# A change to a kernel

A Trainium2 kernel in raw Bass for eight cores. Each change is traced through the code before it is run; then its result is given, and at the end why.

## The inputs

From the reference program:

~~~python
D_MODEL = 1024
BATCH = 1
SEQ = 4096
DEPTH = 1
GRID_W = 64
CTX_LEN = 256
D_MIX = D_MODEL
D_A = D_MIX // 2
D_B = D_MIX - D_A
CHUNK = 128
SGU_GROUPS = 4
SGU_CH = D_A // SGU_GROUPS
NA_HEAD_DIM = 64
NA_HEADS = D_B // NA_HEAD_DIM
WIN_R = 8
WIN_C = 16
D_IN = 3 * D_A + 4 * D_B
BRANCH_WIDTHS = (D_A, D_A, D_A, D_B, D_B, D_B, D_B)
SPLIT_POINTS = tuple(int(s) for s in np.cumsum(BRANCH_WIDTHS)[:-1])
KV_START = 3 * D_A + D_B
KV_END = 3 * D_A + 3 * D_B
EPS = 1e-6
NEG_INF = -1e30
kernel_name = "hybrid_sgu_natten_prefix_block"
_drawn_inputs = setup_inputs
def setup_inputs(seed: int = 0) -> dict:
    key = jax.random.key(seed)
    ks = jax.random.split(key, 16)
    f32 = jnp.float32
    nrm = lambda k, shape: jax.random.normal(k, shape, dtype=f32)
    return {
        "x": nrm(ks[0], (BATCH, SEQ, D_MODEL)),
        "c": nrm(ks[1], (BATCH, D_MODEL)),
        "ctx": nrm(ks[2], (BATCH, CTX_LEN, D_MODEL)),
        "c_ctx": nrm(ks[3], (D_MODEL,)),
        "w_ada": nrm(ks[4], (DEPTH, D_MODEL, 3 * D_MODEL)) * (0.5 * D_MODEL ** -0.5),
        "b_ada": nrm(ks[5], (DEPTH, 3 * D_MODEL)) * 0.02,
        "norm_g": 1.0 + 0.02 * nrm(ks[6], (DEPTH, D_MODEL)),
        "w_in": nrm(ks[7], (DEPTH, D_MODEL, D_IN)) * D_MODEL ** -0.5,
        "sgu_norm_g": 1.0 + 0.02 * nrm(ks[8], (DEPTH, D_A)),
        "w_spatial": nrm(ks[9], (DEPTH, SGU_GROUPS, CHUNK, CHUNK)) * CHUNK ** -0.5,
        "b_spatial": nrm(ks[10], (DEPTH, SGU_GROUPS, CHUNK)) * 0.02,
        "q_norm_g": 1.0 + 0.02 * nrm(ks[11], (DEPTH, NA_HEAD_DIM)),
        "k_norm_g": 1.0 + 0.02 * nrm(ks[12], (DEPTH, NA_HEAD_DIM)),
        "rpb": nrm(ks[13], (DEPTH, NA_HEADS, 2 * WIN_R - 1, 2 * WIN_C - 1)) * 0.02,
        "w_out": nrm(ks[14], (DEPTH, D_MIX, D_MODEL)) * D_MIX ** -0.5,
    }
def setup_inputs(seed=0):
    import zlib
    import numpy as np
    out = dict(_drawn_inputs(seed))
    spreads = {}
    factors = {'ctx': 5.773,
     'b_ada': 6.379,
     'norm_g': 8.0,
     'sgu_norm_g': 8.0,
     'b_spatial': 8.0,
     'q_norm_g': 8.0,
     'k_norm_g': 8.0,
     'rpb': 8.0}
    for name, (base, spread) in spreads.items():
        noise = np.random.default_rng([zlib.crc32(name.encode()), seed]).standard_normal(out[name].shape)
        drawn = base * np.exp(spread * noise) if base else spread * noise
        out[name] = __import__('jax').numpy.asarray(drawn.astype(out[name].dtype))
    for name, factor in factors.items():
        out[name] = (out[name] * factor).astype(out[name].dtype)
    return out
~~~

## The kernel

This version passes the check below. Parts that the changes do not touch are left out, as marked.

~~~python
from contextlib import ExitStack
import numpy as np
import concourse.bass as bass
from concourse import mybir
F32 = mybir.dt.float32
F32R = mybir.dt.float32r
ACT = mybir.ActivationFunctionType
ALU = mybir.AluOpType
AX = mybir.AxisListType
CORES = 8
P = 128
D = 1024
KT = D // P
SEQ, CTX = 4096, 256
DA = 512
# ... lines 16 to 25 left out
TILES = LT + CTX // P
# ... lines 27 to 41 left out
FIRST = OT
# ... lines 43 to 45 left out
LATE_WEIGHTS = 7
BRING = 4
PAIRS = 8 // 2
PRING = 4
SRING, AHEAD = 3, 3
V_STORES = 4
NKV, NIN, NW = 2 * KT, 7 * KT, 9 * KT
# ... lines 53 to 58 stand in the diff
FIRST_K, FIRST_V = (7, 5, 0, 1), (6, 2, 3)
COL_BANKS, TOK_BANKS = (0, 1, 2, 3), (4, 5, 6, 7)
B_SCORE = (2, 0)
B_PT, B_O = 4, (6, 7)
B_OUT = ((2, 3), (0, 1), (4, 5), (6, 7))
HALF = KT // 2
STEPS = [[(k, c) for c in range(4)] for k in range(HALF)] + [[(k, c) for k in range(HALF, KT)] for c in range(4)]
# ... lines 66 to 76 left out
def build_program(nc):
# ... lines 78 to 85 left out
    w_d = inp("weights", [NW, P, DA])
# ... lines 87 to 95 left out
    def sb(name, shape, dt=F32, stack=es):
        return stack.enter_context(nc.sbuf_tensor(name, shape, dt))
    def overlay(name, *stages):
        made, most = [], 0
        for stage in stages:
            with ExitStack() as here:
                made.append([sb(n, s, dt, here) for n, s, dt in stage])
            most = max(most, sum(int(np.prod(s[1:])) for _, s, _ in stage))
        sb(name, [P, most])
        return made
    def sem(name):
        return es.enter_context(nc.semaphore(name))
    ident = sb("ident", [P, P])
# ... lines 109 to 115 left out
    x_sumsq, x_meansq, x_rstd = (sb(n, [P, TILES]) for n in ("x_sumsq", "x_meansq", "x_rstd"))
    h_sumsq, h_meansq, h_rstd = (sb(n, [P, 2, H]) for n in ("h_sumsq", "h_meansq", "h_rstd"))
    v_sumsq, v_meansq, v_rstd = (sb(n, [P, OT, GROUPS]) for n in ("v_sumsq", "v_meansq", "v_rstd"))
    least, den, rden_col = sb("least", [P, SRING]), sb("den", [P, 2, H]), sb("rden_col", [P, H])
    bias, mask = [sb(f"bias{i}", [P, KEYS]) for i in range(BRING)], [sb(f"mask{i}", [P, LAT]) for i in range(2)]
    w_a = sb("w_a", [P, KT, 2, DA], F32R)
    raw = [sb(f"w_raw{i}", [P, DA]) for i in range(RAW)]
# ... lines 123 to 129 stand in the diff
    (w_b,), (q,), out_bufs = overlay(
        "at_queries", [("w_b", [P, KT, 2, DA], F32R)], [("q", [P, 2, H, NG, P], F32R)],
        [(f"x_res{i}", [P, D], F32) for i in range(OT)] + [(f"result{i}", [P, DA], F32) for i in range(4)])
    x_res, result = out_bufs[:OT], out_bufs[OT:]
    x_t, (sg_T,) = overlay("at_silu", [(f"x_t{i}", [P, D], F32) for i in range(2)],
                           [("silu_gT", [P, GROUPS, OWN], F32)])
    (cond_st, *mod_part), (qkn0, qkn1, _, squares), at_scores = overlay(
# ... lines 137 to 140 left out
    (normed_first, _, x_third, _, normed_second, _, x_fourth), streaming, spreading, gating, attending = overlay(
# ... lines 142 to 165 left out
    banks = es.enter_context(nc.psum_tensor("banks", [P, 8, DA], F32))
    bank_pairs = banks[:].rearrange("p b c -> p (b c)")
# ... lines 168 to 175 left out
    vwin_in = [[sem(f"v_win_in{i}_{j}") for j in range(LC)] for i in range(2)]
    bias_in = [sem(f"bias_in{i}") for i in range(BRING)]
    mask_in = [sem(f"mask_in{i}") for i in range(2)]
    xres_in, y_out = sem("x_res_in"), [sem(f"y_out{i}") for i in range(4)]
    ident_cleared, ident_ready, half_ready = sem("ident_cleared"), sem("ident_ready"), sem("half_ready")
    consts_ready, cond_tanhed, cond_cleared, cond_made, picked, pick_made = (
        sem(n) for n in ("consts_ready", "cond_tanhed", "cond_cleared", "cond_made", "picked", "pick_made"))
    mods_summed, mods_taken, mods_turned, cols_made = (
# ... lines 184 to 190 stand in the diff
    k_done, v_done, q_done = sem("k_done"), sem("v_done"), sem("q_done")
    squared, summed, meaned, rooted, qk_normed = (sem("qk_squared"), sem("qk_summed"), sem("qk_meaned"),
                                                  sem("qk_rooted"), sem("qk_normed"))
    turned, turned_hi, turned_split = sem("qk_turned"), sem("qk_turned_hi"), sem("qk_turned_split")
    v_copied, q_copied = sem("v_copied"), sem("q_copied")
    gb_done, gb_tanhed, gb_silued = sem("gb_done"), sem("gb_tanhed"), sem("gb_silued")
    va_done, va_gelued, va_squared, va_meaned, va_rooted, va_normed = (
# ... lines 198 to 204 left out
        sem(n) for n in ("gate_tanhed", "gate_cond_ready", "gate_used", "gate_summed",
                         "gate_spread", "gate_made"))
# ... lines 207 to 213 left out
    product, gated, result_ready = sem("product"), sem("gated"), sem("result_ready")
    def w_slot(n):
        if n < NKV:
            return (w_b if n % 2 else w_a)[:, n // 2]
        return w_a[:, n % KT]
    def x_place(t):
        return {2: x_third, 3: x_fourth}.get(t, x_t[t % 2])
# ... lines 221 to 233 stand in the diff
        if n in POOL_SPLITS:
            return w_split_pool, n - POOL_SPLITS.start + 1
        return w_split, n + 1 - (len(POOL_SPLITS) if n >= POOL_SPLITS.stop else 0)
    mod_places = banks[:, B_MOD, 2 * P:2 * P + 2], banks[:, B_MOD, 2 * P + 2:2 * P + 4]
    def h_seq(t, half):
        return KT + 2 * (t - FIRST) + half
    def h_parts(t, half):
        ks = slice(4 * half, 4 * half + 4)
        return s_hi[t % 2][:, ks], s_lo[t % 2][:, ks]
    def three_products(bank, left, right, first, last):
        nc.tensor.matmul(bank, left[0], right[0], start=first, stop=False)
        nc.tensor.matmul(bank, left[0], right[1], start=False, stop=False)
        return nc.tensor.matmul(bank, left[1], right[0], start=False, stop=last)
    def sides(parity):
        return (slice(0, DH), slice(DH, P))[::1 - 2 * parity]
    def key_places(t, parity):
# ... lines 250 to 252 left out
        return banks[rows, turn_bank(t)].rearrange("p (h c) -> p h c", h=H // 2), rows, hi, lo
    def query_piece(t, parity, row):
        rows, _ = sides(parity)
        groups, at = slice(t // 2 * 2, t // 2 * 2 + 2), slice(2 * (t % 2) + row, P, GR)
        src = banks[rows, TOK_BANKS[t]].rearrange("p (h r b c) -> p h r b c", h=H // 2, r=2, b=2)[:, :, row]
        return src, rows, *(q[rows, part, parity:H:2, groups, at] for part in range(2))
    def group_tokens(ap, g):
        rg, half = divmod(g, 2)
        rows = ap[:, :, rg * GR * GW:(rg + 1) * GR * GW].rearrange("p a (r c) -> p a r c", c=GW)
        return rows[:, :, :, half * HC:(half + 1) * HC]
    with es, nc.Block() as block:
        @block.sync
# ... lines 265 to 271 stand in the diff
            def load_columns(t):
                if t == FIRST:
                    sp.wait_ge(x_turned, 2)
                else:
                    sp.wait_ge(h_made, h_seq(t, 0))
                sp.dma_start(x_cols[:], x_cols_d[t - FIRST]).then_inc(columns_in, 16)
            def load_mod(j):
                if j >= 3:
                    sp.wait_ge(mods_summed, j - 2)
                sp.dma_start(w_mod[j % 3][:].rearrange("p k c -> p (k c)"), wmod_d[j]).then_inc(wmod_in[j % 3], 16)
# ... lines 282 to 285 left out
            def store_v(t):
                sp.wait_ge(v_copied, t + 1)
                for half in range(2):
                    for r in range(2):
                        at = r * GW + half * TPAD
                        sp.dma_start(v_d[half, SLOT_OF[t] + r], v_sb[t % 2][at:at + KC, :]).then_inc(v_out[t % 2], 16)
            sp.dma_start(cols[:], cols_d).then_inc(cols_in, 16)
# ... lines 293 to 304 stand in the diff
            load_x(FIRST + 2)
            load_columns(FIRST + 1)
            for t in range(LATE):
                store_v(t)
            for t in range(LATE, TILES):
                if FIRST + 1 < t + 2 < TILES:
                    load_columns(t + 2)
                if FIRST + 2 < t + 3 < TILES:
                    load_x(t + 3)
                if t < LT:
                    store_v(t)
                if t - LATE < NG:
                    g = t - LATE
# ... lines 318 to 324 stand in the diff
            sp.dma_start(sgu_bc[:], sgu_d.to_broadcast([P, DA])).then_inc(spatial_in, 16)
            for n in range(NKV, NKV + KT):
                load_w(n)
            sp.wait_ge(v_done, TILES)
            sp.dma_start(gate_cond[:], cond_d.to_broadcast([P, D])).then_inc(gate_cond_in, 16)
            for b in range(2):
                sp.wait_ge(v_out[b], V_STORES * 16 * LT // 2)
# ... lines 332 to 414 left out
        def _(pool):
            nc.gpsimd.memset(ident[:], 0.0).then_inc(ident_cleared, 1)
            nc.gpsimd.memset(minus_half[:], -0.5).then_inc(half_ready, 1)
            pool.wait_ge(ident_cleared, 1)
            nc.gpsimd.affine_select(out=ident[:], in_=ident[:], compare_op=ALU.not_equal, fill=1.0, base=0,
                                    pattern=[[-1, P]], channel_multiplier=1).then_inc(ident_ready, 1)
# ... lines 421 to 424 left out
            def root_x(t):
                pool.wait_ge(x_meaned, t + 1)
                nc.gpsimd.tensor_tensor(x_rstd[:, t:t + 1], x_meansq[:, t:t + 1], minus_half[:, 0:1],
                                        ALU.pow).then_inc(x_rooted, 1)
# ... lines 429 to 443 left out
            def split_w(n):
                pool.wait_ge(w_hi, n + 1)
                w = w_slot(n)
                nc.gpsimd.tensor_tensor(w[:, 1, :], raw[n % RAW][:], w[:, 0, :].bitcast(F32), ALU.subtract
                                        ).then_inc(w_split_pool, 1)
            for t in range(OT):
                root_heads(TILES + t)
            for n in POOL_SPLITS:
                split_w(n)
# ... lines 453 to 464 left out
            for c in range(GROUPS):
                pool.wait_ge(ga_silued, c + 1)
                pool.wait_ge(branch_used, GROUPS)
                nc.gpsimd.tensor_tensor(branch[c][:], branch[c][:], mixed[:, c, :], ALU.mult
# ... lines 469 to 472 left out
        def _(pe):
            def turn_x(t, half):
                if half == 0:
                    pe.wait_ge(*x_norm_count(t))
                if t == LATE:
                    pe.wait_ge(*taken(0, half))
                for k in range(4):
                    at = (4 * half + k) * P
                    last = nc.tensor.transpose(banks[:, B_X[t][half], k * P:(k + 1) * P],
                                               normed_place(t)[:, at:at + P], ident[:])
                last.then_inc(x_turned, 1)
            def spread_rstd(t):
                pe.wait_ge(x_rooted, t + 1)
                if t > FIRST:
                    pe.wait_ge(h_made, h_seq(t, 0))
                nc.tensor.transpose(banks[:, B_RSTD, 0:P], x_rstd[:, t:t + 1].to_broadcast([P, P]), ident[:]
                                    ).then_inc(rstd_spread, 1)
            def tile_product(t, bank, weights, k):
                rows = slice(t * P, (t + 1) * P) if t < OT else slice(0, P)
                left = ((act_hi, act_lo) if t < OT else (s_hi[t % 2], s_lo[t % 2]))
                return three_products(banks[:, bank], [a[:, k, rows] for a in left],
                                      [weights[:, k, 0, :], weights[:, k, 1, :]], k == 0, k == KT - 1)
            def turn_heads(i, bank):
                pe.wait_ge(qk_normed, i + 1)
                for k in range(H // 2):
                    at = slice(k * P, (k + 1) * P)
                    last = nc.tensor.transpose(banks[:, bank, at], qkn[i % 2][:, at], ident[:])
                last.then_inc(turned, 1)
            def turn_keys(t):
                if t < 2:
                    pe.wait_ge(v_copied, t + 2)
                elif t == 2:
                    pe.wait_ge(qk_normed, FIRST)
# ... lines 506 to 515 stand in the diff
                else:
                    pe.wait_ge(cols_made, j)
                pe.wait_ge(wmod_in[j % 3], 16 * (j // 3 + 1))
                for k in range(KT):
                    rows = slice(k % QUADS * (P // QUADS), (k % QUADS + 1) * (P // QUADS))
                    last = nc.tensor.matmul(banks[rows, B_MOD, 0:2 * P], cond_st[:, k, :], w_mod[j % 3][:, k, :],
                                            start=(k < QUADS), stop=(k >= KT - QUADS))
                last.then_inc(mods_summed, 1)
            def turn_mods(j):
                if j == 0:
                    pe.wait_ge(pick_made, 1)
                pe.wait_ge(mods_taken, j + 1)
                for s in range(2):
# ... lines 529 to 537 stand in the diff
                for weights, first_banks, done in ((w_a, FIRST_K, k_done), (w_b, FIRST_V, v_done)):
                    for t, bank in enumerate(first_banks):
# ... lines 540 to 547 stand in the diff
                pe.wait_ge(qk_normed, t - 1 if t >= FIRST + 2 else FIRST_K.index(k_bank(t)) + 1)
                for k in range(KT):
                    last = tile_product(t, k_bank(t), w_a, k)
                last.then_inc(k_done, 1)
                if key_turns(t, "k") is not None:
                    turn_keys(key_turns(t, "k"))
            def values(t):
# ... lines 555 to 558 left out
                for k in range(KT):
                    last = tile_product(t, v_bank(t), w_b, k)
                last.then_inc(v_done, 1)
                if key_turns(t, "v") is not None:
# ... lines 563 to 570 left out
            def block_of_products(n, block_banks, by_tokens, free, done, between=lambda step: None):
                for step, pairs in enumerate(STEPS):
                    for k, c in pairs:
# ... lines 574 to 582 left out
                        last = three_products(banks[:, block_banks[c]], left, right, k == 0, k == KT - 1)
# ... lines 584 to 606 left out
            def spread_gate():
                pe.wait_ge(gate_summed, 1)
                pe.wait_ge(ua_gelued, 2)
                for i in range(KT):
                    last = nc.tensor.transpose(bank_pairs[:, i * P:(i + 1) * P],
                                               gate_col[:, i:i + 1].to_broadcast([P, P]), ident[:])
                last.then_inc(gate_spread, 1)
            block_of_products(NKV + 2 * KT, TOK_BANKS, True, lambda t: pe.wait_ge(turned_split, TILES + t + 1), va_done)
            def mix(step):
# ... lines 616 to 618 left out
                for t in range(OT):
                    pe.wait_ge(va_normed, t + 1)
                    for g in range(GROUPS):
                        at = slice(g * P, (g + 1) * P)
                        last = nc.tensor.matmul(banks[:, TOK_BANKS[t], at], v_gate[:, t, at], ws_T[:, g, :],
# ... lines 624 to 647 left out
            def turn_probs(t):
# ... lines 649 to 654 left out
                for j, (first, n) in enumerate(CHUNKS):
                    at = B_PT * DA + j * P
                    last = nc.tensor.transpose(bank_pairs[0:n, at:at + P], scores[t % SRING][:, first:first + n], ident[:])
                last.then_inc(p_turned, 1)
            def sum_values(u):
# ... lines 660 to 670 left out
                for j, (_, n) in enumerate(CHUNKS):
                    if j < LC and pair == 0:
                        pe.wait_ge(vwin_in[g % 2][j], 16 * (g // 2 + 1))
                    for parity in range(2):
                        t, h = 2 * u + parity, 2 * pair + parity
                        v = v_win[g % 2][j][0:n, h * DH:(h + 1) * DH] if j < LC else v_ctx[:, j - LC, h * DH:(h + 1) * DH]
                        last = nc.tensor.matmul(banks[parity * DH:(parity + 1) * DH, B_O[g % 2], at], v,
                                                p_T[t % PRING][0:n, j, :], start=(j == 0), stop=(j == len(CHUNKS) - 1))
                last.then_inc(summed_v, 1)
            def turn_denominators(g):
# ... lines 681 to 685 left out
                for a in range(GROUPS):
                    at = slice(a * P, (a + 1) * P)
                    last = nc.tensor.transpose(banks[:, B_O[1 - g % 2], at], rden[:, at], ident[:])
                last.then_inc(recip_turned, 1)
            def out_products(i, half, second):
                rows = slice(i * P, (i + 1) * P)
                n0 = NIN + second * KT + half * (KT // 2)
                for j in range(KT // 2):
# ... lines 694 to 697 left out
                    last = three_products(banks[:, B_OUT[i][half]], (act_hi[:, k, rows], act_lo[:, k, rows]),
# ... lines 699 to 742 left out
        def _(act):
            def round_w(n):
                act.wait_ge(raw_in[n % RAW], 16 * (n // RAW + 1))
                if n >= NKV + KT:
                    before, k = divmod(n - NKV - KT, KT)
                    if k < KT - 1 or n >= NIN + KT:
                        act.wait_ge(w_used, (KT - 1) * before + k + 1)
                    else:
                        act.wait_ge((q_done, gb_done, va_done, ua_done, ga_done)[before], GROUPS)
                elif n >= NKV:
                    act.wait_ge(k_done, TILES)
# ... lines 754 to 767 stand in the diff
                    act.wait_ge(mods_turned, j - 1)
                nc.scalar.activation(mod_part[j % 2][:], banks[:, B_MOD, 0:2 * P], ACT.Copy).then_inc(mods_taken, 1)
            def tanh_cond():
                act.wait_ge(cols_in, 16)
                nc.scalar.activation(cond_tanh[:], cols[:, C_COND:C_COND + 2 * KT], ACT.Tanh, scale=0.5
                                     ).then_inc(cond_tanhed, 1)
            def take_x(t, half):
                act.wait_ge(x_turned, 2 * t + half + 1)
                nc.scalar.activation(xn_T[:, 4 * half:4 * half + 4, t * P:(t + 1) * P],
                                     banks[:, B_X[t][half]].rearrange("p (k c) -> p k c", k=4), ACT.Copy
                                     ).then_inc(x_taken_act, 1)
            def make_first_h(j):
                act.wait_ge(cols_made, j + 1)
                if j == 0:
                    for half in range(2):
                        act.wait_ge(*taken(FIRST - 1, half))
                if j >= 2:
                    act.wait_ge(h_split, j - 1)
                nc.scalar.activation(hf[j % 2][:, 0:FIRST * P], xn_T[:, j, :], ACT.Identity, scale=a_col[:, 0, j:j + 1],
                                     bias=b_col[:, 0, j:j + 1]).then_inc(h_made, 1)
                act.wait_ge(h_made, j + 1)
                nc.scalar.activation(act_hi[:, j, 0:FIRST * P], hf[j % 2][:, 0:FIRST * P], ACT.Copy
                                     ).then_inc(h_rounded, 1)
# ... lines 791 to 800 left out
            def square_heads(i):
                if i < TILES:
                    act.wait_ge(k_done, i + 1)
                    bank = k_bank(i)
                else:
                    act.wait_ge(q_done, i - TILES + 1)
                    bank = TOK_BANKS[i - TILES]
                if i:
                    act.wait_ge(summed, i)
                nc.scalar.activation(squares[:], banks[:, bank], ACT.Square).then_inc(squared, 1)
            def copy_v(t):
# ... lines 812 to 814 left out
                nc.scalar.activation(v_sb[t % 2][:] if t < LT else v_ctx[:, t - LT, :], banks[:, v_bank(t)],
                                     ACT.Copy).then_inc(v_copied, 1)
            def round_keys(t):
                act.wait_ge(turned, t + 1)
                for parity in range(2):
                    src, rows, hi, _ = key_places(t, parity)
                    nc.scalar.activation(hi, src, ACT.Identity, scale=cols[rows, C_GK:C_GK + 1]).then_inc(turned_hi, 1)
            def round_queries(t):
                act.wait_ge(turned, TILES + t + 1)
                for parity in range(2):
                    for row in range(2):
                        src, rows, hi, _ = query_piece(t, parity, row)
# ... lines 827 to 849 stand in the diff
                if j + 1 < KT:
                    take_mods(j + 1)
            square_x(FIRST)
            square_x(FIRST + 1)
            square_heads(0)
            square_heads(1)
            copy_v(0)
# ... lines 857 to 866 left out
            for t in range(FIRST, TILES):
# ... lines 868 to 870 left out
                if t + 2 < TILES:
                    square_x(t + 2)
                square_heads(t)
                if key_turns(t, "k") is not None:
                    round_keys(key_turns(t, "k"))
                if t == TILES - 1:
                    for k in range(4):
                        round_w(NKV + k)
                copy_v(t)
                if key_turns(t, "v") is not None:
                    round_keys(key_turns(t, "v"))
            round_keys(TILES - 1)
            for k in range(4, KT):
                round_w(NKV + k)
            act.wait_ge(gate_cond_in, 16)
            nc.scalar.activation(gate_tanh[:], gate_cond[:], ACT.Tanh, scale=0.5).then_inc(gate_tanhed, 1)
            n = NKV + KT
            for k in range(HALF):
                round_w(n + k)
            for t in range(OT):
                square_heads(TILES + t)
            for step in range(HALF):
                for t in QUERY_TURNS.get(step, ()):
                    round_queries(t)
                for k in (2 * step, 2 * step + 1):
                    round_w(n + HALF + k)
            n += KT
            for c in range(GROUPS):
                act.wait_ge(gb_done, c + 1)
                nc.scalar.activation(sg_T[:, c, :], banks[:, COL_BANKS[c]], ACT.Tanh, scale=0.5).then_inc(gb_tanhed, 1)
            for k in range(HALF, KT):
                round_w(n + k)
            n += KT
            for k in range(HALF):
                round_w(n + k)
            for t in range(OT):
                act.wait_ge(va_done, t + 1)
                nc.scalar.activation(v_gate[:, t, :], banks[:, TOK_BANKS[t]], ACT.Gelu).then_inc(va_gelued, 1)
# ... lines 909 to 913 left out
                for g in range(GROUPS):
                    at = slice(g * P, (g + 1) * P)
                    last = nc.scalar.activation(squares[:, at], v_gate[:, t, at], ACT.Square,
                                                accum_out=v_sumsq[:, t, g:g + 1])
                last.then_inc(va_squared, 1)
            for k in range(HALF, KT):
                round_w(n + k)
            n += KT
            for k in range(HALF):
                round_w(n + k)
            for c in range(GROUPS):
                act.wait_ge(ua_done, c + 1)
                act.wait_ge(mix_biased, OT)
                nc.scalar.activation(branch[c][:], banks[:, COL_BANKS[c]], ACT.Gelu).then_inc(ua_gelued, 1)
            for k in range(HALF, KT):
                round_w(n + k)
            n += KT
            def exp_item(t):
# ... lines 932 to 936 left out
                nc.scalar.activation(scores[s][:], scores[s][:], ACT.Exp, scale=-1.0,
                                     bias=least[:, s:s + 1], accum_out=den[:, g % 2, h:h + 1]
                                     ).then_inc(exped, 1)
            def copy_probs(t):
# ... lines 941 to 946 left out
                nc.scalar.activation(p_T[t % PRING][0:rows, 0:LC, :],
                                     banks[0:rows, B_PT].rearrange("p (j c) -> p j c", j=LC), ACT.Copy
                                     ).then_inc(p_copied_a, 1)
            def tanh_gate(c):
                act.wait_ge(ga_done, c + 1)
                act.wait_ge(branch_used, c + 1)
                nc.scalar.activation(branch[c][:], banks[:, TOK_BANKS[c]], ACT.Tanh, scale=0.5
                                     ).then_inc(ga_tanhed, 1)
            def round_outa(c):
                act.wait_ge(outa_made, c + 1)
                act.wait_ge(ga_done, GROUPS)
                nc.scalar.activation(act_hi[:, c, :], branch[c][:], ACT.Copy).then_inc(outa_rounded, 1)
            for k in range(HALF):
                round_w(n + k)
# ... lines 961 to 969 left out
            for t in range(AHEAD + GROUPS, ITEMS + AHEAD):
# ... lines 971 to 973 left out
                if 0 <= t - LATE_WEIGHTS < HALF:
                    round_w(NIN + HALF + t - LATE_WEIGHTS)
                if t >= H + 5 and t % H == 5:
                    g = t // H - 1
                    act.wait_ge(outb_made, g + 1)
                    nc.scalar.activation(group_tokens(act_hi[:, 4:8], g), group_tokens(sg_T[:], g), ACT.Copy
                                         ).then_inc(outb_rounded, 1)
            act.wait_ge(outb_made, NG)
            nc.scalar.activation(group_tokens(act_hi[:, 4:8], NG - 1), group_tokens(sg_T[:], NG - 1), ACT.Copy
                                 ).then_inc(outb_rounded, 1)
            for n in range(NIN + KT, NW):
                round_w(n)
        @block.vector
        def _(dve):
            def split_w(n):
                dve.wait_ge(w_hi, n + 1)
                w = w_slot(n)
# ... lines 991 to 1000 stand in the diff
                dve.wait_ge(x_turned, 2 * t + 2)
                nc.vector.tensor_copy(xn_T[:, 4:KT, t * P:(t + 1) * P],
                                      banks[:, B_X[t][1]].rearrange("p (k c) -> p k c", k=4)).then_inc(x_taken_dve, 1)
            def modulate(t, half):
                s, c = h_seq(t, half), int(t >= LT)
                dve.wait_ge(columns_in, 16 * (t - FIRST + 1))
                dve.wait_ge(rstd_spread, t - FIRST + 1)
                dve.wait_ge(h_split, s - 1)
                for k in range(4):
                    j, at = 4 * half + k, slice(k * P, (k + 1) * P)
                    last = nc.vector.scalar_tensor_tensor(
                        out=hf[s % 2][:, at], in0=x_cols[:, j], scalar=a_col[:, c, j:j + 1],
                        in1=banks[:, B_RSTD, 0:P], op0=ALU.mult, op1=ALU.mult)
                last.then_inc(h_made, 1)
            def split_h(t, half):
# ... lines 1016 to 1018 left out
                for k in range(4):
                    j, at = 4 * half + k, slice(k * P, (k + 1) * P)
                    last = nc.vector.scalar_tensor_tensor(
                        out=lo[:, k], in0=hf[s % 2][:, at], scalar=b_col[:, c, j:j + 1], in1=hi[:, k].bitcast(F32),
                        op0=ALU.add, op1=ALU.subtract)
                last.then_inc(h_split, 1)
            def sum_heads(i):
# ... lines 1026 to 1028 left out
                nc.vector.tensor_reduce(h_sumsq[:, i % 2], squares[:].rearrange("p (h d) -> p h d", h=H), AX.X, ALU.add
# ... lines 1030 to 1033 left out
                nc.vector.tensor_scalar(h_meansq[:, i % 2], h_sumsq[:, i % 2], 1.0 / DH, EPS, ALU.mult, ALU.add).then_inc(meaned, 1)
            def norm_heads(i):
                bank = k_bank(i) if i < TILES else TOK_BANKS[i - TILES]
# ... lines 1037 to 1039 left out
                nc.vector.tensor_tensor(
                    qkn[i % 2][:].rearrange("p (h d) -> p h d", h=H), banks[:, bank].rearrange("p (h d) -> p h d", h=H),
                    h_rstd[:, i % 2].unsqueeze(2).to_broadcast([P, H, DH]), ALU.mult).then_inc(qk_normed, 1)
            def split_keys(t):
                for parity in range(2):
                    src, rows, hi, lo = key_places(t, parity)
                    dve.wait_ge(turned_hi, 2 * t + parity + 1)
                    last = nc.vector.scalar_tensor_tensor(
                        out=lo, in0=src, scalar=cols[rows, C_GK:C_GK + 1], in1=hi.bitcast(F32),
                        op0=ALU.mult, op1=ALU.subtract)
                last.then_inc(turned_split, 1)
            def split_queries(t):
                for parity in range(2):
                    dve.wait_ge(turned_hi, 2 * (TILES + t) + parity + 1)
                    for row in range(2):
                        src, rows, hi, lo = query_piece(t, parity, row)
                        for b in range(2):
                            last = nc.vector.scalar_tensor_tensor(
                                out=lo[:, :, b], in0=src[:, :, b], scalar=gq[rows], in1=hi[:, :, b].bitcast(F32),
                                op0=ALU.mult, op1=ALU.subtract)
                last.then_inc(turned_split, 1)
            def make_cols(j):
                dve.wait_ge(mods_turned, j + 1)
                shift, scale = mod_places
# ... lines 1064 to 1076 stand in the diff
            nc.vector.scalar_tensor_tensor(out=cond_st[:, :, 0:2].rearrange("p k c -> p c k"), in0=halves(cond_tanh[:]),
                                           scalar=1.0, in1=halves(cols[:, C_COND:C_COND + 2 * KT]), op0=ALU.add,
                                           op1=ALU.mult).then_inc(cond_made, 1)
            dve.wait_ge(ident_ready, 1)
            nc.vector.tensor_reduce(pick[:], ident[:].rearrange("p (q c) -> p c q", q=QUADS)[:, 0:2, :], AX.X, ALU.add
                                    ).then_inc(picked, 1)
            dve.wait_ge(picked, 1)
            nc.vector.tensor_scalar(pick[:], pick[:], 0.5, None, ALU.mult).then_inc(pick_made, 1)
            dve.wait_ge(cols_in, 16)
            nc.vector.tensor_scalar(scale1[:], cols[:, C_SCALE:C_SCALE + KT], 1.0, None, ALU.add)
# ... lines 1087 to 1115 stand in the diff
            for half in range(2):
                modulate(FIRST, half)
            sum_heads(1)
            for half in range(2):
                split_h(FIRST, half)
            norm_heads(0)
            norm_heads(1)
# ... lines 1123 to 1128 left out
            for t in range(FIRST, TILES):
# ... lines 1130 to 1135 left out
                if t + 2 < TILES:
                    mean_x(t + 2)
                sum_heads(t)
                if key_turns(t, "k") is not None:
# ... lines 1140 to 1143 left out
                if t == TILES - 1:
                    for k in range(4):
                        split_w(NKV + k)
                if key_turns(t, "v") is not None:
                    split_keys(key_turns(t, "v"))
            split_keys(TILES - 1)
            for k in range(4, KT):
                split_w(NKV + k)
            dve.wait_ge(gate_tanhed, 1)
            nc.vector.scalar_tensor_tensor(out=gate_cond[:], in0=gate_tanh[:], scalar=1.0, in1=gate_cond[:],
                                           op0=ALU.add, op1=ALU.mult).then_inc(gate_cond_ready, 1)
            dve.wait_ge(gate_cond_ready, 1)
            def sum_gate(k):
                dve.wait_ge(wgate_in[k % 2], 16 * (k // 2 + 1))
                nc.vector.tensor_tensor_reduce(
                    out=w_gate[k % 2][:], in0=w_gate[k % 2][:], in1=gate_cond[:], scale=0.5, scalar=0.0,
                    op0=ALU.mult, op1=ALU.add, accum_out=gate_col[:, k:k + 1]).then_inc(gate_used, 1)
            for k in range(HALF):
                split_w(NKV + KT + k)
# ... lines 1163 to 1174 left out
            split_w(NKV + KT + HALF)
            split_queries(1)
            split_w(NKV + KT + HALF + 1)
            norm_heads(TILES + 3)
            split_queries(2)
            split_w(NKV + KT + HALF + 2)
            split_w(NKV + KT + HALF + 3)
            split_queries(3)
            for c in range(GROUPS):
                dve.wait_ge(gb_tanhed, c + 1)
                nc.vector.scalar_tensor_tensor(out=sg_T[:, c, :], in0=sg_T[:, c, :], scalar=1.0,
                                               in1=banks[:, COL_BANKS[c]], op0=ALU.add, op1=ALU.mult
                                               ).then_inc(gb_silued, 1)
            n = NKV + 3 * KT
            for k in range(HALF):
                split_w(n + k)
                sum_gate(HALF + k)
            dve.wait_ge(gate_used, KT)
            nc.vector.tensor_tensor(gate_col[:], gate_col[:], cols[:, C_GATE:C_GATE + KT], ALU.add
                                    ).then_inc(gate_summed, 1)
            def mean_values(t):
                dve.wait_ge(va_squared, t + 1)
                nc.vector.tensor_scalar(v_meansq[:, t], v_sumsq[:, t], 1.0 / P, EPS, ALU.mult, ALU.add
                                        ).then_inc(va_meaned, 1)
            def norm_values(t):
                dve.wait_ge(va_rooted, t + 1)
                for g in range(GROUPS):
                    at = slice(g * P, (g + 1) * P)
                    last = nc.vector.scalar_tensor_tensor(out=v_gate[:, t, at], in0=v_gate[:, t, at],
                                                          scalar=v_rstd[:, t, g:g + 1], in1=sgu_bc[:, at],
                                                          op0=ALU.mult, op1=ALU.mult)
# ... lines 1206 to 1212 left out
            for k in range(HALF, KT):
                split_w(n + k)
            n += KT
            for k in range(2):
                split_w(n + k)
            for t in range(OT):
                dve.wait_ge(mix_done, t + 1)
                nc.vector.tensor_tensor(mixed[:, :, t * P:(t + 1) * P],
                                        banks[:, TOK_BANKS[t]].rearrange("p (g c) -> p g c", g=GROUPS), bs_bc[:],
                                        ALU.add).then_inc(mix_biased, 1)
            for k in range(2, HALF):
                split_w(n + k)
            dve.wait_ge(mix_biased, OT)
            for c in range(GROUPS):
                dve.wait_ge(ua_gelued, c + 1)
                nc.vector.scalar_tensor_tensor(out=mixed[:, c, :], in0=branch[c][:], scalar=0.5,
                                               in1=mixed[:, c, :], op0=ALU.mult, op1=ALU.mult).then_inc(branch_used, 1)
            split_w(n + HALF)
            dve.wait_ge(gate_spread, 1)
            nc.vector.tensor_copy(gate_bc[:], bank_pairs[:, 0:D]).then_inc(gate_made, 1)
            for k in range(HALF + 1, KT):
                split_w(n + k)
            n += KT
            def add_bias(t):
# ... lines 1237 to 1243 left out
                nc.vector.tensor_tensor_reduce(
                    out=scores[s][:], in0=bank_pairs[:, at:at + KEYS], in1=bias[t % BRING][:], scale=1.0,
                    scalar=HIGHEST, op0=ALU.add, op1=ALU.min, accum_out=least[:, s:s + 1]
                ).then_inc(added, 1)
            def copy_probs(t):
# ... lines 1249 to 1253 left out
                nc.vector.tensor_copy(p_T[t % PRING][:, LC:, :],
                                      banks[:, B_PT + 1, 0:CTX].rearrange("p (j c) -> p j c", j=2)
                                      ).then_inc(p_copied_d, 1)
            def silu_gate(c):
                dve.wait_ge(ga_tanhed, c + 1)
                nc.vector.scalar_tensor_tensor(out=branch[c][:], in0=branch[c][:], scalar=1.0,
                                               in1=banks[:, TOK_BANKS[c]], op0=ALU.add, op1=ALU.mult
# ... lines 1261 to 1265 left out
            for k in range(HALF):
                split_w(n + k)
# ... lines 1268 to 1276 left out
            def invert(g):
# ... lines 1278 to 1282 left out
                nc.vector.tensor_scalar(rden[:].rearrange("p (h d) -> p h d", h=H),
                                        rden_col[:].unsqueeze(2).to_broadcast([P, H, DH]), 0.5, None, ALU.mult
                                        ).then_inc(recip_ready, 1)
            def by_group(bank):
                return banks[:, bank].rearrange("p (a c r) -> p a r c", a=GROUPS, r=GR)
            def scale_gate(g):
                dve.wait_ge(recip_turned, g + 1)
                gate = group_tokens(sg_T[:], g)
                nc.vector.tensor_tensor(gate, by_group(B_O[1 - g % 2]), gate, ALU.mult).then_inc(gate_scaled, 1)
            def gate_outputs(g):
# ... lines 1293 to 1295 left out
                nc.vector.tensor_tensor(out, by_group(B_O[g % 2]), out, ALU.mult).then_inc(outb_made, 1)
# ... lines 1297 to 1301 left out
            for t in range(AHEAD + GROUPS, ITEMS + AHEAD):
# ... lines 1303 to 1305 left out
                if 1 <= t - LATE_WEIGHTS <= HALF:
                    split_w(NIN + HALF + t - LATE_WEIGHTS - 1)
# ... lines 1308 to 1318 left out
            for n in range(NIN + KT, NW):
                split_w(n)
            dve.wait_ge(xres_in, 16 * OT)
            for r in range(2 * OT):
# ... lines 1323 to 1327 left out
                nc.vector.tensor_tensor(result[r % 4][:], banks[:, B_OUT[i][half]], gate_bc[:, at], ALU.mult
                                        ).then_inc(gated, 1)
                dve.wait_ge(gated, r + 1)
                nc.vector.tensor_tensor(result[r % 4][:], result[r % 4][:], x_res[i][:, at], ALU.add
# ... lines 1332 to 1340 left out
        rg, half = divmod(g, 2)
# ... lines 1342 to 1356 left out
def kernel(x, c, ctx, c_ctx, w_ada, b_ada, norm_g, w_in, sgu_norm_g, w_spatial, b_spatial, q_norm_g, k_norm_g, rpb,
# ... lines 1358 to 1365 left out
    both = lambda v: np.tile(f(v)[0], 2)[:, None]
# ... lines 1367 to 1375 left out
    weights = np.concatenate([np.stack([k_b, v_b], axis=1).reshape(2 * KT, P, DA), q_b, g_b, v_a, u_a, g_a, out])
    shared = {
        "cols": cols, "cond": cond, "w_mod": w_mod, "w_gate": w_gate, "weights": weights,
# ... lines 1379 to 1384 left out
    for core in range(CORES):
# ... lines 1386 to 1388 left out
        table_rows = [list(range(TR)) for _ in range(NG // 2)]
# ... lines 1390 to 1399 left out
~~~

## The check

Each version is built for the chip and then run in the instruction-level simulator with its race detector on. The run must end, and the outputs must be finite and agree with the reference within bounds. A version can fail by a data race, a semaphore race, a deadlock, NaN or inf, wrong values, a read of memory that it has not written, or a refusal by the build. The simulator fills memory that was never written with NaN and refuses most reads of bytes that still belong to an earlier tile.

## Change 1, to the kernel above

~~~diff
--- before.py
+++ after.py
@@ -53,6 +53,7 @@
 C_NORM, C_SHIFT, C_SCALE, C_GATE, C_COND, C_GQ, C_GK, NCOL = (*(i * KT for i in range(5)), 6 * KT, 6 * KT + 1, 6 * KT + 2)
 SLOT_OF = [GR + 2 * i for i in range(OT)] + [0, 2, GR + ROWS, GR + ROWS + 2]
 B_MOD, QUADS = 4, 4
+WARM_UP, WARM_ON = 24, 4
 B_X = ((7, 1), (0, 5), (2, 3), (6, 1))
 B_RSTD = 4
 B_TURN = (1, 2, 3)
@@ -123,7 +124,6 @@
     act_hi, act_lo = sb("act_hi", [P, KT, OWN], F32R), sb("act_lo", [P, KT, OWN], F32R)
     v_ctx = sb("v_ctx", [P, CTX // P, DA])
     gate_bc = sb("gate_bc", [P, D])
-    square_out = gate_bc
     (*w_mod, xn_T), (k_T,) = overlay(
         "at_keys", [(f"w_mod{i}", [P, KT, 2 * P], F32) for i in range(3)] + [("xn_T", [P, KT, FIRST * P], F32)],
         [("k_T", [P, H, SLOTS * GW + CTX], F32R)])
@@ -184,7 +184,6 @@
         sem(n) for n in ("mods_summed", "mods_taken", "mods_turned", "cols_made"))
     w_hi, w_split, w_split_pool, w_used = sem("w_hi"), sem("w_split"), sem("w_split_pool"), sem("w_used")
     x_squared, x_meaned, x_rooted, x_normed = sem("x_squared"), sem("x_meaned"), sem("x_rooted"), sem("x_normed")
-    x_squared_dve, x1_normed = sem("x_squared_dve"), sem("x1_normed")
     columns_in, rstd_spread = sem("x_columns_in"), sem("x_rstd_spread")
     x_turned, x_taken_act, x_taken_dve = sem("x_turned"), sem("x_taken_act"), sem("x_taken_dve")
     h_made, h_rounded, h_split = sem("h_made"), sem("h_rounded"), sem("h_split")
@@ -221,13 +220,11 @@
     def x_arrived(t):
         return (x_in[t], 16) if t < FIRST else (x_in[t % 2], 16 * (t // 2))
     def x_norm_count(t):
-        return (x1_normed, 1) if t == 1 else (x_normed, max(t, 1))
+        return x_normed, t + 1
     def taken(t, half):
         if t < 2:
             return x_taken_act, 2 * t + half + 1
         return (x_taken_dve, t - 1) if half else (x_taken_act, t + 3)
-    def x_square_count(t):
-        return t + 1 - (t >= 1) - (t >= 3)
     def normed_place(t):
         return (normed_first, normed_second, x_third, x_fourth)[t]
     def split_count(n):
@@ -265,7 +262,7 @@
         def _(sp):
             def load_x(t):
                 if t >= FIRST + 2:
-                    sp.wait_ge(x_squared, x_square_count(t - 2))
+                    sp.wait_ge(x_squared, t - 1)
                 elif t >= FIRST:
                     sp.wait_ge(*x_norm_count(t - FIRST))
                 sp.dma_start(x_place(t)[:], x_d[t]).then_inc(x_arrived(t)[0], 16)
@@ -293,12 +290,11 @@
             for t in range(FIRST):
                 load_x(t)
             load_mod(0)
-            load_mod(1)
             for j in range(KT):
                 load_w(2 * j)
                 load_w(2 * j + 1)
-                if j + 2 < KT:
-                    load_mod(j + 2)
+                if j + 1 < KT:
+                    load_mod(j + 1)
             load_x(FIRST)
             load_columns(FIRST)
             load_x(FIRST + 1)
@@ -318,7 +314,7 @@
                     at = g // 2 * (H * TR * TW) + TPAD + WC - 1 - g % 2 * (WC // 2)
                     sp.dma_start(table_d[g].rearrange("q n c -> n q c"),
                                  bass.AP(rpb_d.tensor, at, [[TW, H * TR], [-1, HC], [1, KC]])).then_inc(table_out, 16)
-            sp.wait_ge(x_squared, TILES - 2)
+            sp.wait_ge(x_squared, TILES)
             sp.dma_start(ws_T[:].rearrange("p g c -> p (g c)"), ws_d).then_inc(spatial_in, 16)
             sp.dma_start(bs_bc[:].rearrange("p g c -> p (g c)"), bs_d.to_broadcast([P, GROUPS * P])
                          ).then_inc(spatial_in, 16)
@@ -506,10 +502,9 @@
                 else:
                     pe.wait_ge(turned_split, t - 2)
                 turn_heads(t, turn_bank(t))
-            pe.wait_ge(ident_ready, 1)
-            for t in range(FIRST):
-                for half in range(2):
-                    turn_x(t, half)
+            def warm(count, bank=B_X[FIRST - 1][0]):
+                for _ in range(count):
+                    nc.tensor.matmul(banks[:, bank, 0:P], ident[:], ident[:], start=True, stop=True)
             def sum_mods(j):
                 if j == 0:
                     pe.wait_ge(cond_made, 1)
@@ -529,9 +524,17 @@
                     last = nc.tensor.matmul(mod_places[s], mod_part[j % 2][:, s * P:(s + 1) * P], pick[:],
                                             start=True, stop=True)
                 last.then_inc(mods_turned, 1)
-            for j in range(2):
-                sum_mods(j)
-                turn_mods(j)
+            pe.wait_ge(ident_ready, 1)
+            warm(WARM_UP)
+            for t in range(FIRST - 1):
+                for half in range(2):
+                    turn_x(t, half)
+                warm(WARM_ON)
+            sum_mods(0)
+            for half in range(2):
+                turn_x(FIRST - 1, half)
+            turn_mods(0)
+            warm(2 * WARM_ON, B_X[0][0])
             for j in range(KT):
                 pe.wait_ge(w_split, 2 * j + 2)
                 pe.wait_ge(h_split, j + 1)
@@ -540,8 +543,17 @@
                         last = tile_product(t, bank, weights, j)
                         if j == KT - 1:
                             last.then_inc(done, 1)
-                    if j + 2 < KT:
-                        (sum_mods if weights is w_a else turn_mods)(j + 2)
+                        if j == 0 and weights is w_a:
+                            if t == 1:
+                                sum_mods(1)
+                            if t == 2:
+                                turn_mods(1)
+                        if j == 0 and weights is w_b and t == 1:
+                            sum_mods(2)
+                    if 0 < j < KT - 2 and weights is w_a:
+                        sum_mods(j + 2)
+                    if j < KT - 2 and weights is w_b:
+                        turn_mods(j + 2)
                     if j == KT - 1 and weights is w_a:
                         spread_rstd(FIRST)
             def keys(t):
@@ -754,14 +766,10 @@
                 nc.scalar.activation(w_slot(n)[:, 0, :], raw[n % RAW][:], ACT.Copy).then_inc(w_hi, 1)
             def square_x(t):
                 act.wait_ge(*x_arrived(t))
-                if t >= 2:
-                    act.wait_ge(x_squared, x_square_count(t) - 1)
+                if t:
+                    act.wait_ge(x_squared, t)
                 nc.scalar.activation(junk[:], x_place(t)[:], ACT.Square, accum_out=x_sumsq[:, t:t + 1]
                                      ).then_inc(x_squared, 1)
-            def norm_x(t):
-                act.wait_ge(x_rooted, t + 1)
-                nc.scalar.activation(normed_place(t)[:], x_place(t)[:], ACT.Copy, scale=x_rstd[:, t:t + 1]
-                                     ).then_inc(x_normed, 1)
             def take_mods(j):
                 act.wait_ge(mods_summed, j + 1)
                 if j >= 2:
@@ -827,23 +835,23 @@
                         last = nc.scalar.activation(hi, src, ACT.Identity, scale=gq[rows])
                     last.then_inc(turned_hi, 1)
             tanh_cond()
-            square_x(0)
-            norm_x(0)
-            square_x(2)
-            norm_x(2)
-            take_x(0, 0)
-            norm_x(3)
-            take_x(0, 1)
-            take_x(1, 0)
-            take_x(1, 1)
+            for t in range(FIRST):
+                square_x(t)
+            for t in range(2):
+                for half in range(2):
+                    take_x(t, half)
+            take_mods(0)
             take_x(2, 0)
+            round_w(0)
             take_x(3, 0)
-            take_mods(0)
             make_first_h(0)
+            round_w(1)
             take_mods(1)
-            round_w(0)
-            round_w(1)
-            for j in range(1, KT):
+            for n in (2, 3):
+                round_w(n)
+            make_first_h(1)
+            take_mods(2)
+            for j in range(2, KT):
                 make_first_h(j)
                 round_w(2 * j)
                 round_w(2 * j + 1)
@@ -991,10 +999,7 @@
                 nc.vector.tensor_tensor(w[:, 1, :], raw[n % RAW][:], w[:, 0, :].bitcast(F32), ALU.subtract
                                         ).then_inc(w_split, 1)
             def mean_x(t):
-                if t in (1, 3):
-                    dve.wait_ge(x_squared_dve, 1 + t // 2)
-                else:
-                    dve.wait_ge(x_squared, x_square_count(t))
+                dve.wait_ge(x_squared, t + 1)
                 nc.vector.tensor_scalar(x_meansq[:, t:t + 1], x_sumsq[:, t:t + 1], 1.0 / D, EPS,
                                         ALU.mult, ALU.add).then_inc(x_meaned, 1)
             def take_x(t):
@@ -1064,13 +1069,10 @@
                 nc.vector.tensor_scalar(b_col[:, :, j], shift, cols[:, C_SHIFT + j:C_SHIFT + j + 1], None, ALU.add)
                 nc.vector.tensor_scalar(a_col[:, :, j], scale, scale1[:, j:j + 1],
                                         cols[:, C_NORM + j:C_NORM + j + 1], ALU.add, ALU.mult).then_inc(cols_made, 1)
-            def square_x(t):
-                dve.wait_ge(*x_arrived(t))
-                if t > 1:
-                    dve.wait_ge(x_squared_dve, 1)
-                nc.vector.tensor_tensor_reduce(
-                    out=square_out[:], in0=x_place(t)[:], in1=x_place(t)[:], scale=1.0, scalar=0.0, op0=ALU.mult,
-                    op1=ALU.add, accum_out=x_sumsq[:, t:t + 1]).then_inc(x_squared_dve, 1)
+            def norm_x(t):
+                dve.wait_ge(x_rooted, t + 1)
+                nc.vector.tensor_scalar(normed_place(t)[:], x_place(t)[:], x_rstd[:, t:t + 1], None, ALU.mult
+                                        ).then_inc(x_normed, 1)
             dve.wait_ge(cond_tanhed, 1)
             dve.wait_ge(cond_cleared, 1)
             halves = lambda ap: ap.rearrange("p (c k) -> p c k", c=2)
@@ -1087,29 +1089,33 @@
             nc.vector.tensor_scalar(gq[:], cols[:, C_GQ:C_GQ + 1], -DH ** -0.5, None, ALU.mult
                                     ).then_inc(consts_ready, 1)
             mean_x(0)
-            square_x(1)
             mean_x(1)
-            dve.wait_ge(x_rooted, 2)
-            nc.vector.tensor_scalar(normed_place(1)[:], x_place(1)[:], x_rstd[:, 1:2], None, ALU.mult
-                                    ).then_inc(x1_normed, 1)
-            mean_x(2)
-            square_x(3)
-            mean_x(3)
+            for t in range(FIRST):
+                norm_x(t)
+                if t + 2 < FIRST:
+                    mean_x(t + 2)
             take_x(2)
-            take_x(3)
             dve.wait_ge(consts_ready, 1)
             make_cols(0)
+            take_x(3)
+            split_w(0)
             for j in range(KT):
                 dve.wait_ge(h_rounded, j + 1)
                 own = slice(0, FIRST * P)
                 nc.vector.tensor_tensor(act_lo[:, j, own], hf[j % 2][:, own], act_hi[:, j, own].bitcast(F32),
                                         ALU.subtract).then_inc(h_split, 1)
                 if j == 0:
+                    split_w(1)
                     make_cols(1)
-                split_w(2 * j)
-                split_w(2 * j + 1)
-                if 0 < j < KT - 1:
-                    make_cols(j + 1)
+                    split_w(2)
+                    split_w(3)
+                if j == 1:
+                    make_cols(2)
+                if j > 1:
+                    split_w(2 * j)
+                    split_w(2 * j + 1)
+                    if j + 1 < KT:
+                        make_cols(j + 1)
             mean_x(FIRST)
             mean_x(FIRST + 1)
             sum_heads(0)
~~~

### Trace

1. The hunks in order:
- Constants `WARM_UP, WARM_ON = 24, 4`.
- `square_out` removed (an alias of `gate_bc`).
- Semaphores `x_squared_dve`, `x1_normed` removed.
- `x_norm_count(t)` becomes `x_normed, t + 1`; `x_square_count` removed.
- SP: `load_x` waits `x_squared` t-1.
- SP: `load_mod(j+1)` follows each weight pair; `load_mod(1)` is no longer ahead of them.
- SP: the spatial load waits `x_squared` TILES.
- PE: `warm` added (banks 6 and 7); `turn_x`, `sum_mods`, `turn_mods` reordered (bank 4).
- PE: mods 1 and 2 placed inside trip j=0.
- ACT: all four first squares into `junk`; `norm_x` removed; takes, roundings and mods reordered.
- DVE: `mean_x` waits `x_squared` t+1; `norm_x` added, `square_x` removed; splits and `make_cols` reordered.

2. Square counts. ACT runs `square_x` for 0..3, then 4, 5, then t+2 up to TILES-1. Each adds 1, so after tile t the value is t+1. `if t: act.wait_ge(x_squared, t)` orders each `junk` write after the previous one. `mean_x(t)` waits t+1, exactly its own tile. `load_x(6)` waits 5, so tile 4, which used `x_t[0]`, has been read. The spatial load waits TILES, the full total. All agree.

3. Could `junk` overlap a tile now live? Its declaration is left out. Before the change, ACT wrote it in `square_x(2)` after `norm_x(0)`, with tiles 2 and 3 in their places and `normed_second` possibly in use. The new writes occur with the same tiles live. No printed line places a new live buffer over it.

4. Norm counts. DVE's `norm_x` runs 0, 1, 2, 3 and is the only writer of `x_normed`, so tile t gives t+1. `turn_x(3,0)` waits 4. `load_x(4)` waits 1 and `load_x(5)` waits 2; both the square and the norm of the old tile are then done, since the norm needs `x_rooted`, hence the mean, hence the square. Tiles 2 and 3 are normalised in place, after their square by the same chain. `tensor_scalar` with a [P,1] scalar in SBUF is the form already used for tile 1.

5. Mean and root chain. DVE issues mean 0, mean 1, norm 0, mean 2, norm 1, mean 3, norm 2, norm 3. Pool's `root_x(t)` waits `x_meaned` t+1. Norm 0 needs root 0 and norm 2 needs root 2, fed by mean 2, issued earlier. The squares need only arrivals. Pool's loop around `root_x` is left out but unchanged. No cycle.

6. Warm matmuls, bank 6. PE waits `ident_ready`, then 24 fp32 products of `ident` go to `banks[:, 6, 0:P]`; four more follow each of tiles 0, 1, 2. Those tiles use banks 7,1 / 0,5 / 2,3. Nobody reads bank 6 before `turn_x(3,0)` overwrites it on the same queue. The Trainium skill on TensorE says matmuls start and complete in program order, so PSUM writes land in issue order. These are single groups with start, and later products into banks 6 and 7 begin with start too, so stale bits do no harm.

7. Warm matmuls, bank 7: does ACT still read tile 0 half 0 there? `warm(2 * WARM_ON, B_X[0][0])` comes after `turn_mods(0)`, which waits `mods_taken` 1. ACT issues `take_mods(0)` after `take_x(0,0)` on a strict FIFO. A more direct edge is `if t == LATE: pe.wait_ge(*taken(0, half))`. The value of LATE is left out; bank 1, shared by tile 0 and tile 3, needs it to be 3. Then PE has waited `x_taken_act` 1 and the read is complete. Closed by that wait.

8. Start-up order across engines. PE: tiles 0, 1, 2, `sum_mods(0)`, tile 3, `turn_mods(0)`. ACT: takes 1 to 4, `take_mods(0)` (needs `mods_summed` 1, no tile 3 needed), `take_x(2,0)` (count 5), `round_w(0)`, `take_x(3,0)` (count 6). PE's tile 3 needs DVE's norms and ACT counts 1 and 2. DVE: `take_x(2)` needs `x_turned` 6, `make_cols(0)` needs `mods_turned` 1, reached after tile 3; `take_x(3)` needs 8, already issued. `split_w(0)` needs `w_hi` 1. ACT's `make_first_h(0)` needs `cols_made` 1, `x_taken_act` 6 and `x_taken_dve` 2: `taken(3,0)` is t+3=6, `taken(3,1)` is t-1=2. All reachable.

9. Trip j=0. DVE: `h_split` 1, `split_w(1)` (`w_hi` 2 from `round_w(1)`). PE needs `w_split` 2, `h_split` 1; runs K tiles 0 and 1; `sum_mods(1)` waits `cols_made` 1 and `wmod_in[1]` 16. ACT's `take_mods(1)` directly follows `round_w(1)`. `turn_mods(1)` waits `mods_taken` 2 after K tile 2. DVE's `make_cols(1)` gives `cols_made` 2. V tile 1, then `sum_mods(2)` waits 2. ACT: rounds 2, 3, `make_first_h(1)` (`cols_made` 2), `take_mods(2)` (`mods_summed` 3, `mods_turned` 1). `turn_mods(2)` closes the trip. DVE at j=1 runs `make_cols(2)`.

10. Bank 4 between these. `sum_mods(j)` overwrites only after `cols_made` j, so DVE's read of `mod_places` is finished; `turn_mods(j)` writes only after `mods_taken` j+1. Product banks are 7,5,0,1 and 6,2,3, so bank 4's start flags clear none of their bits. `mod_part[0]` is rewritten for mod 2 only after `mods_turned` 1. No collision.

11. Middle trip, j=3. PE needs `w_split` 8, `h_split` 4; after K, `sum_mods(5)` waits `cols_made` 5, from `make_cols(4)` in DVE trip 3, which waits `mods_turned` 5 from PE trip 2. ACT's `take_mods(5)` sits in its trip 4 after `make_first_h(4)`, needing `cols_made` 5 and `h_split` 3. Each edge points backward. Last: j=5 does mod 7; j=6 and 7 do none. ACT takes mod 7 and DVE makes it in trip 6. Each of 0..7 occurs once.

12. SP loads. `load_mod(5)`, needed by PE at j=3, follows weights 8 and 9 and waits `mods_summed` 3. The guard in `load_w` is left out; even with two raw slots it would need only the split of weight 7, which PE's trip 3 already requires. `load_mod(3)` waits `mods_summed` 1 before overwriting `w_mod[0]`. Arrival counts 16*(j//3+1) stay right.

13. Loop exit. `spread_rstd(FIRST)` writes bank 4 at j=7 after `h_split` 8, hence `cols_made` 8. It waits `x_rooted` 5, fed by ACT `square_x(4)` and DVE `mean_x(4)`, neither waiting on that PE trip. `split_w` still goes 0..15 in order, matching `w_hi`.

14. Forecast. No printed line yields a fault. The riskiest new access is the warm write into bank 7, closed by the `taken(0, half)` wait in `turn_x` with `mods_taken` behind it. The residue is what omitted lines (`junk`'s place, Pool's order) might hold. A pass is expected.

Verdict before the run: it passes the check (chance of passing: 88 in 100).

### Result

The version passed the check. It also gave the right result on a Trainium2 chip.

## Why change 1 passed

A near version failed with a data race:

~~~text
PsumBankConflict: PSUM bank conflict (core 0): Activation READ(banks) and the earlier PE WRITE(banks) both use PSUM bank 6, partitions 0-31, and nothing orders them: the earlier instruction is PE instruction #82 and engine Activation is only synchronized with PE instructions through #72.
Prior Instruction I-727 :  PE Matmult out=[dt.float32@banks_set+3072:[[4096, 128], [1, 128]]] in=[dt.float32@ident_set:[[128, 128], [1, 128]], dt.float32@ident_set:[[128, 128], [1, 128]]] start_tensor_calc=True stop_tensor_calc=True tile_size=(128, 128) tile_position=(0, 0) 
[cut]
~~~

From that version to this one:

~~~diff
--- before.py
+++ after.py
@@ -54,5 +54,5 @@
 SLOT_OF = [GR + 2 * i for i in range(OT)] + [0, 2, GR + ROWS, GR + ROWS + 2]
 B_MOD, QUADS = 4, 4
-B_WARM, WARM_UP, WARM_ON = 6, 24, 4
+WARM_UP, WARM_ON = 24, 4
 B_X = ((7, 1), (0, 5), (2, 3), (6, 1))
 B_RSTD = 4
@@ -503,7 +503,7 @@
                     pe.wait_ge(turned_split, t - 2)
                 turn_heads(t, turn_bank(t))
-            def warm(count):
+            def warm(count, bank=B_X[FIRST - 1][0]):
                 for _ in range(count):
-                    nc.tensor.matmul(banks[:, B_WARM, 0:P], ident[:], ident[:], start=True, stop=True)
+                    nc.tensor.matmul(banks[:, bank, 0:P], ident[:], ident[:], start=True, stop=True)
             def sum_mods(j):
                 if j == 0:
@@ -535,5 +535,5 @@
                 turn_x(FIRST - 1, half)
             turn_mods(0)
-            warm(WARM_ON)
+            warm(2 * WARM_ON, B_X[0][0])
             for j in range(KT):
                 pe.wait_ge(w_split, 2 * j + 2)
~~~

The easiest place to break was the warm burst after `turn_mods(0)`. PE has already written tile 3 half 0 into bank 6 (`B_X[3][0]`), and ACT's `take_x(3, 0)` reads it after `x_turned` 7. Nothing makes PE wait for that read.

The near version sent this burst to `B_WARM`, bank 6. Counting PE array instructions from 1: 24 warm, three tiles of 8 transposes and 4 warm (60), 8 in `sum_mods(0)` (68), and 4 for tile 3 half 0 (72). Then come 4 for half 1 (76), 2 in `turn_mods(0)` (78) and 4 warm (82). The message's #72 and #82 fit exactly. The message prints no ACT instruction id, but #72 is the last transpose of tile 3 half 0, the one that brings `x_turned` to 7, and `take_x(3, 0)` is the ACT read of bank 6 that waits for that count. The message gives the rule: two engines on one bank and quadrant need an order. The PSUM page says the same of the chip.

Here `warm(2 * WARM_ON, B_X[0][0])` uses bank 7. Its reader `take_x(0, 0)` precedes `take_mods(0)` on ACT's strict FIFO, and `turn_mods(0)` waits `mods_taken` 1. `pe.wait_ge(*taken(0, half))` also covers it if `LATE`, whose value is not printed, is 3. The earlier bursts in bank 6 come before tile 3 is turned, so `x_turned` 7 orders them before the read.

The trace in hindsight. The forecast was right. Step 7 decided it: bank 7's reader is finished before the last burst. Step 6 closed the earlier bursts in bank 6. Step 7 leans on the unprinted `LATE`, but its `mods_taken` route stands without it. Step 3 rested on the unprinted place of `junk`, step 5 on Pool's left-out loop, and step 12 on `load_w`'s left-out guard; the pass settles these for the simulator, and the chip gave the right result. The trace did not say why bank 6 would have been unsafe for the last burst.

To carry over. When dummy matmuls are added to keep the PE busy, check for each burst that the last reader of its PSUM bank is waited for at that very point, since a bank that is free before a real write has an unfinished reader after it.
